# A change to a kernel

A Trainium2 kernel in raw Bass for eight cores. Each change is traced through the code before it is run; then its result is given, and at the end why.

## The inputs

From the reference program:

~~~python
D_MODEL = 1024
BATCH = 8
SEQ = 2048
DEPTH = 1
DEC_BATCH = 32
DEC_SEQ = 32
PAST_LEN = 4096
CHUNK = 64
D_CONV = D_MODEL
D_POOL = D_MODEL
CONV_W = 3
POOL_WINDOWS = (2, 4, 8, 16)
N_POOL_GROUPS = len(POOL_WINDOWS)
POOL_GW = D_POOL // N_POOL_GROUPS
POOL_HIST = max(POOL_WINDOWS) - 1
PLE_DIM = 256
N_IN_COLS = 4 * D_CONV + 2 * D_POOL + 2 * D_MODEL
EPS = 1e-6
kernel_name = "gated_conv_pool_streaming_encoder_step"
def setup_inputs(seed: int = 0) -> dict:
    key = jax.random.key(seed)
    ks = jax.random.split(key, 20)
    f32 = jnp.float32
    nrm = lambda k, shape, scale: jax.random.normal(k, shape, f32) * scale
    return {
        "x_prompt": nrm(ks[0], (BATCH, SEQ, D_MODEL), 1.0),
        "x_sample": nrm(ks[1], (DEC_BATCH, DEC_SEQ, D_MODEL), 1.0),
        "p_prompt": nrm(ks[2], (DEPTH, BATCH, SEQ, PLE_DIM), 1.0),
        "p_sample": nrm(ks[3], (DEPTH, DEC_BATCH, DEC_SEQ, PLE_DIM), 1.0),
        "cache_conv": nrm(ks[4], (DEPTH, DEC_BATCH, CONV_W - 1, D_CONV), 1.0),
        "state_pool": nrm(ks[5], (DEPTH, DEC_BATCH, POOL_HIST, D_POOL), 1.0),
        "g_pre": 1.0 + nrm(ks[6], (DEPTH, D_MODEL), 0.05),
        "w_in": nrm(ks[7], (DEPTH, D_MODEL, N_IN_COLS), D_MODEL ** -0.5),
        "conv_w": nrm(ks[8], (DEPTH, CONV_W, D_CONV), CONV_W ** -0.5),
        "conv_b": nrm(ks[9], (DEPTH, D_CONV), 0.02),
        "w_grp": nrm(ks[10], (DEPTH, N_POOL_GROUPS, POOL_GW, POOL_GW), POOL_GW ** -0.5),
        "pool_scale": 1.0 + nrm(ks[11], (DEPTH, D_POOL), 0.05),
        "w_a_out": nrm(ks[12], (DEPTH, D_CONV, D_MODEL), D_CONV ** -0.5),
        "w_b_out": nrm(ks[13], (DEPTH, D_POOL, D_MODEL), D_POOL ** -0.5),
        "w_o": nrm(ks[14], (DEPTH, D_MODEL, D_MODEL), D_MODEL ** -0.5),
        "g_post": 1.0 + nrm(ks[15], (DEPTH, D_MODEL), 0.05),
        "w_ple": nrm(ks[16], (DEPTH, PLE_DIM, D_MODEL), PLE_DIM ** -0.5),
        "w_pgate": nrm(ks[17], (DEPTH, D_MODEL, D_MODEL), D_MODEL ** -0.5),
    }
~~~

## The kernel

This version passes the check below. Parts that the changes do not touch are left out, as marked.

~~~python
from contextlib import ExitStack
import numpy as np
import concourse.bass as bass
import concourse.mybir as mybir
from concourse.bass_utils import run_bass_kernel_spmd
F32 = mybir.dt.float32
BF16 = mybir.dt.bfloat16
AF = mybir.ActivationFunctionType
ALU = mybir.AluOpType
ENGS = ('pe', 'act', 'dve', 'pool', 'sp')
N_CORES = 8
D = 1024
EPS = 1e-6
WINS = (2, 4, 8, 16)
S_XA, S_BA, S_CA, S_ZA, S_XB, S_ZB, S_GA, S_GB = range(8)
SECS = (S_XA, S_CA, S_BA, S_ZA, S_ZB)
LAT = 0.12
DMA_RATE = 0.30
DMA_LEAD = 1.3
SW_LEAD = 2.3
DMA_START = 2.6
DMA_TAIL = 0.7
MM = 0.2157
def mm_us(n):
    return n / 2400.0 + 0.0025
def act_us(n, ptrs=0):
    return 0.19 + n / 1200.0 + 0.09 * ptrs
def dve_us(n):
    return 0.16 + n / 960.0
def chain_us(n):
    return 0.31 + n / 960.0
def pool_us(n):
    return 0.25 + n * 0.00205
class Region:
    __slots__ = ('name', 'lastw', 'since')
    def __init__(self, name):
        self.name = name
        self.lastw = []
        self.since = []
class Slot:
    __slots__ = ('ap', 'gate', 'owner', 'past', 'name')
    def __init__(self, ap, name, gate=()):
        self.ap = ap
        self.name = name
        self.gate = list(gate)
        self.owner = None
        self.past = []
class Buf:
    __slots__ = ('pools', 'slot', 'left', 'every', 'reg')
    def __init__(self, pools, name):
        self.pools = pools
        self.slot = None
        self.left = 0
        self.every = []
        self.reg = Region(name)
    @property
    def ap(self):
        return self.slot.ap
class Op:
    __slots__ = ('eng', 'emit', 'dur', 'key', 'deps', 'opens', 'bufs', 'dma', 'sem', 'users', 'missing',
                 'ready', 'done', 'at', 'clk', 'know', 'waits', 'tag', 'seq', 'hold', 'out')
class Plan:
    def __init__(self):
        self.all = []
        self.now = 0.0
        self.seqs = {}
        self.filler = None
        self.filler_until = 0.0
    def op(self, eng, emit, dur, key, ins=(), outs=(), opens=(), dma=None, sem=None, after=(), tag='', seq=None, hold=0.0, out=False):
        o = Op()
        o.eng, o.emit, o.dur, o.key, o.dma, o.sem, o.tag = eng, emit, dur, key, dma, sem, tag
        o.opens = list(opens)
        o.users, o.missing, o.ready, o.done, o.at = [], 0, 0.0, None, None
# ... lines 74 to 108 left out
    def schedule(self):
        for o in self.all:
            for y in o.deps:
                y.users.append(o)
            o.missing = len(o.deps)
        ready = {e: [] for e in ENGS}
        free = {'pe': 1.3, 'act': 1.3, 'dve': 1.1, 'pool': 1.0, 'sp': 0.3}
        order = {e: [] for e in ENGS}
        rings = {'sp': [], 'act': [], 'pool': []}
        events = []
        left = len(self.all)
        now = 0.0
        dma_t = 0.0
        def arrive(o):
            ready[o.eng].append(o)
            ready[o.eng].sort(key=lambda z: z.key)
# ... lines 125 to 127 left out
        def finish(o, t):
# ... lines 129 to 135 left out
            for u in o.users:
                u.missing -= 1
                if u.missing == 0:
                    if u.hold:
                        events.append((now + u.hold, len(events), u, None))
                    else:
                        arrive(u)
        turn = {}
        def place(o):
            if o.seq is not None and o.seq[1] != turn.get(o.seq[0], 0):
                return False
            got = []
            for b in o.opens:
                if b.slot is not None:
                    continue
                pick = None
                for pool in b.pools:
                    for s in pool:
                        if s.owner is None and all(g.done is not None for g in s.gate):
                            if pick is None or (s.past[-1].at if s.past else -1.0) < (pick.past[-1].at if pick.past else -1.0):
                                pick = s
                    if pick is not None:
                        break
                if pick is None:
                    for b2, s in got:
                        s.owner = None
                        b2.slot = None
                    return False
                pick.owner = b
                b.slot = pick
                got.append((b, pick))
            for b, s in got:
                o.deps = o.deps + s.past + s.gate
                if o.dma is not None and o.sem is None:
                    o.sem = s.name
            if o.seq is not None:
                turn[o.seq[0]] = o.seq[1] + 1
            return True
        def ring_step(t):
            nonlocal dma_t
            while True:
                heads = [r for r in rings.values() if r and r[0][0] <= dma_t + 1e-9]
                nxt = [r[0][0] for r in rings.values() if r and r[0][0] > dma_t + 1e-9]
                if not heads:
                    if nxt and min(nxt) <= t:
                        dma_t = min(nxt)
                        continue
                    dma_t = t
                    return
                rate = DMA_RATE / len(heads)
                end = min([dma_t + r[0][1] / rate for r in heads] + nxt + [t])
                for r in heads:
                    r[0][1] -= rate * (end - dma_t)
                dma_t = end
                for r in heads:
                    if r[0][1] <= 1e-6:
                        o = r.pop(0)[2]
                        events.append((end + DMA_TAIL, len(events), o, False))
                if end >= t - 1e-12:
                    return
        def ring_next():
            heads = [r for r in rings.values() if r and r[0][0] <= dma_t + 1e-9]
            nxt = [r[0][0] for r in rings.values() if r and r[0][0] > dma_t + 1e-9]
            if heads:
                rate = DMA_RATE / len(heads)
                return min([dma_t + r[0][1] / rate for r in heads] + nxt)
            return min(nxt) if nxt else None
        while left:
            moved = True
            while moved:
                moved = False
                for e in ENGS:
                    if free[e] > now + 1e-9:
                        continue
                    for i, o in enumerate(ready[e][:40]):
                        if place(o):
                            ready[e].pop(i)
                            o.at = now
                            order[e].append(o)
                            free[e] = now + o.dur
                            if o.dma is None:
                                events.append((now + o.dur + LAT, len(events), o, True))
                            else:
                                rings[e].append([max(now + o.dur + (SW_LEAD if e == 'pool' else DMA_LEAD), DMA_START), o.dma, o])
                            left -= 1
                            moved = True
                            break
                    else:
                        if e == 'pe' and self.filler is not None and now < self.filler_until and self.filler_dep.done is not None:
                            o = self.op('pe', self.filler, 0.45 if now < 9.0 else 0.23, 1e6, after=[self.filler_dep], tag='fill')
                            self.all.pop()
                            o.at = now
                            order[e].append(o)
                            free[e] = now + o.dur
                            self.filler_buf.every.append(o)
                            events.append((now + o.dur + LAT, len(events), o, True))
                            moved = True
            times = [f for f in free.values() if f > now + 1e-9] + [ev[0] for ev in events if ev[0] > now + 1e-9]
            rn = ring_next()
            if rn is not None:
                times.append(max(rn, now + 1e-6))
            if not times:
                if left:
                    stuck = [(e, o.tag, o.key) for e in ENGS for o in ready[e][:6]]
                    raise RuntimeError(f"stuck at {now}: {stuck}")
                break
            now = min(times)
            ring_step(now)
            due = sorted([ev for ev in events if ev[0] <= now + 1e-9], key=lambda z: z[0:2])
# ... lines 245 to 253 left out
        every = [o for e in ENGS for o in order[e]]
        pos = {id(o): n for e in ENGS for n, o in enumerate(order[e])}
        every.sort(key=lambda o: (o.at, pos[id(o)]))
        cnt = {}
        known = {e: {} for e in ENGS}
        for o in every:
# ... lines 260 to 268 left out
            for v, y in sorted(ds.values(), key=lambda z: -z[1].at):
# ... lines 270 to 276 left out
                kn[c] = v
            if o.dma is None:
                c, inc = o.eng, 1
            else:
                c, inc = o.sem, 16
            cnt[c] = cnt.get(c, 0) + inc
            o.clk = (c, cnt[c])
            o.know = dict(kn)
        self.cnt = cnt
    def out_sems(self):
        last = {}
        for o in self.order['sp']:
            if o.out:
                last[o.sem] = o.at
        return sorted(last, key=last.get)
    def emit_all(self, nc, stack):
        sems = {c: stack.enter_context(nc.semaphore("s_" + c)) for c in self.cnt}
        block = stack.enter_context(nc.Block())
        names = {'pe': 'tensor', 'act': 'scalar', 'dve': 'vector', 'pool': 'gpsimd', 'sp': 'sync'}
        for eng in ENGS:
            def body(e, eng=eng):
                for o in self.order[eng]:
                    for c, v in o.waits:
                        e.wait_ge(sems[c], v)
                    sem = sems[o.clk[0]]
                    inc = 16 if o.dma is not None else 1
                    o.emit(e, lambda ins, sem=sem, inc=inc: ins.then_inc(sem, inc))
                if eng == 'sp':
                    for c in self.out_sems():
                        e.wait_ge(sems[c], self.cnt[c])
# ... lines 307 to 310 left out
def build_program():
    nc = bass.Bass("TRN2", target_bir_lowering=False)
    def din(name, shape):
        return nc.dram_tensor(name, shape, F32, kind="ExternalInput").ap()
    def dout(name, shape):
        return nc.dram_tensor(name, shape, F32, kind="ExternalOutput").ap()
# ... lines 317 to 332 left out
    wfold = nc.dram_tensor("wfold", [8 * 128, D], BF16, kind="Internal").ap()
    P = Plan()
    OP = P.op
    st = ExitStack()
    with st:
        def sb(name, shape, dt):
            return st.enter_context(nc.sbuf_tensor(name, shape, dt))
        def pool(name, n, shape, dt):
            return [Slot(sb(f"{name}{i}", shape, dt), f"{name}{i}") for i in range(n)]
# ... lines 342 to 368 left out
        def f32slots(t, n, name, gate=()):
            v = t[:].bitcast(F32)
            return [Slot(v[:, i * 1024:(i + 1) * 1024], f"{name}{i}", gate) for i in range(n)]
        banks = [Slot(st.enter_context(nc.psum_tensor(f"ps{b}", [128, 512], F32)), f"ps{b}") for b in range(8)]
# ... lines 373 to 375 left out
        p_wh = []
        p_hq = [Slot(t[:, jj, 0:1024], f"hq{n}{jj}") for n, t in enumerate((vT, qT)) for jj in (6, 7)]
        p_x = f32slots(wo_, 4, "xs") + f32slots(wpg_, 4, "xt")
        p_A = pool("tA", 3, [128, 512], F32)
# ... lines 380 to 389 left out
        R = {}
        def res(name):
            if name not in R:
                R[name] = Region(name)
            return R[name]
        def bank():
            return Buf([banks], "bank")
        idf = Buf([p_s], "idf")
        def f_idf(e, d):
            d(e.memset(idf.ap[:, 0:128], 1.0))
        OP('pool', f_idf, 0.2, -30.9, opens=[idf], tag='idf')
        def f_idf2(e, d):
            d(e.affine_select(out=idf.ap[:, 128:256], in_=idf.ap[:, 0:128], pattern=[[-1, 128]],
                              compare_op=ALU.is_equal, fill=0.0, base=0, channel_multiplier=1))
# ... lines 404 to 408 left out
        def f_c(e, d):
            e.memset(epsc[:], EPS)
            d(e.memset(mhalf[:], -0.5))
# ... lines 412 to 418 left out
        def warm(n):
            def f(e, d):
                ins = None
                for _ in range(n):
                    ins = e.matmul(wb.ap[:, 0:128], lhsT=ident_b[:], rhs=ident_b[:], start=True, stop=True)
                d(ins)
            return f
# ... lines 426 to 428 left out
        for half in range(2):
# ... lines 430 to 432 left out
            for b in range(2 if half == 0 else 3):
# ... lines 434 to 436 left out
                k.N = 128 if k.samp else 512
                k.rel = b * 512
                k.tok = 2048 if k.samp else half * 1024 + b * 512
                k.tiles = []
                for t in range(k.N // 128):
                    tl = Blk()
                    tl.blk = k
                    tl.rel = k.rel + t * 128
                    tl.row = k.tok + t * 128
                    tl.gi = tl.row // 128
                    k.tiles.append(tl)
                info.blocks.append(k)
            info.tiles = [t for k in info.blocks for t in k.tiles]
            halves.append(info)
        H1, H2 = halves
        def hreg(tl):
            return res(f"h_{tl.gi}")
        def areg(name, j, k):
            return res(f"{name}_{j}_{k.half}_{k.b}")
        T0 = 11.0
        PU = 6 * 8 * MM
        SU = 6 * 8 * mm_us(128)
# ... lines 459 to 466 left out
        def norm(tl, key, key_load, pe_tr, load_after=(), hbs=None, hold=0.0, loaded=None):
# ... lines 468 to 472 left out
            else:
                x = Buf([p_x], f"x{gi}")
                o = OP('sp', lambda e, d: d(e.dma_start(out=x.ap, in_=xd[tl.row:tl.row + 128, :])), 0.42, key_load, opens=[x], dma=0.524,
                       after=load_after, tag=f'ldx{gi}', seq='x' if gi < 8 else None)
            tl.load = o
# ... lines 478 to 483 left out
            for h in range(2):
# ... lines 485 to 488 left out
                norm_ops.append(o)
            hv = hT[half]
            if pe_tr:
                tb = bank()
                def f_tr(e, d):
                    ins = None
                    bv = tb.ap[:].bitcast(BF16)
                    for k in range(8):
                        ins = e.transpose(out=bv[:, k * 128:(k + 1) * 128], in_=hb.ap[:, k * 128:(k + 1) * 128], identity=ident_b[:])
                    d(ins)
                o = OP('pe', f_tr, 0.6, key + 0.5, ins=[hb, res("ident")], opens=[tb], tag=f'tr{gi}')
                tl.done_r = hreg(tl)
                OP('dve', lambda e, d: d(e.tensor_copy(out=hv[:, :, tl.rel:tl.rel + 128], in_=tb.ap[:].bitcast(BF16).rearrange("p (k c) -> p k c", k=8))),
                   0.7, key + 0.6, ins=[tb], outs=[hreg(tl)], tag=f'ev{gi}')
                if hbs is not None:
                    early_tr.append(o)
            else:
                o = OP('sp', lambda e, d: d(e.dma_start_transpose(out=hv[:, :, tl.rel:tl.rel + 128], in_=hb.ap[:])), 1.7, key + 0.5,
                       ins=[hb], outs=[hreg(tl)], dma=0.45, sem=f"htr{gi % 4}", tag=f'dtr{gi}')
                if hbs is not None:
                    early_tr.append(o)
        def blkw(t, b):
            return t[b * 128:(b + 1) * 128, :].rearrange("p (k c) -> p k c", k=8)
        def load_w(src, key, pools, name, after=(), rd=(), mb=0.524):
            w = Buf(pools, name)
            w_op = OP('pool', lambda e, d: d(e.dma_start(out=w.ap[:], in_=src)), 0.56, key, ins=list(rd), opens=[w], dma=mb, after=after, tag=name, seq='w')
            return w, w_op
        pe_hist = []
        def group(key, bk, N, parts, w, act, ins, opens, tag):
            def f(e, d):
                ins_ = None
                for kk in range(8):
                    ins_ = e.matmul(bk.ap[:, parts[0]:parts[1]], lhsT=w.ap[:, kk, :], rhs=act(kk), start=(kk == 0), stop=(kk == 7))
                d(ins_)
            o = OP('pe', f, 8 * mm_us(N), key, ins=ins, outs=([] if opens else [bk]), opens=([bk] if opens else []), tag=tag)
            pe_hist.append(o)
            return o
        def kview(ap, k):
            if k.samp:
                return ap[:, 0:128].rearrange("p (s c) -> p s c", s=4)
            return ap[:, 0:k.N]
        def tview(t, j, k):
            if k.samp:
                return t[:, j, k.rel:k.rel + 128].rearrange("p (s c) -> p s c", s=4)
            return t[:, j, k.rel:k.rel + k.N]
        def win(ap, k, off, lo, hi):
            if k.samp:
                return ap[:, 0:4 * (off + 32)].rearrange("p (s c) -> p s c", s=4)[:, :, lo:hi]
            return ap[:, lo:hi]
        def p1_groups(j, k, ws, key, tilewise, gs):
            N = k.N
            hv = hT[k.half]
            bks = [bank() for _ in gs]
            gops = []
            if tilewise:
                for n, tl in enumerate(k.tiles):
                    for i, g in enumerate(gs):
                        c0 = n * 128
                        go = group(key + 1.73 * max(i, n) + 0.1 * n + 0.01 * i, bks[i], 128, (c0, c0 + 128), ws[g],
                                   lambda kk, tl=tl: hv[:, kk, tl.rel:tl.rel + 128], [ws[g], hreg(tl)], n == 0, f'p1t_{j}_{k.b}_{g}_{n}')
                        gops.append(go)
            else:
                for i, g in enumerate(gs):
                    gops.append(group(key + 8 * mm_us(N) * i, bks[i], N, (0, N), ws[g], lambda kk: hv[:, kk, k.rel:k.rel + N],
                                      [ws[g]] + [hreg(t) for t in k.tiles], True, f'p1_{k.half}_{j}_{k.b}_{g}'))
            return bks, gops
        def p1_conv(j, k, ws, key, tilewise):
            N = k.N
            Es = 32 if k.samp else N
            (b_xa, b_ca, b_ba, b_za), gops = p1_groups(j, k, ws, key, tilewise, (0, 1, 2, 3))
            cw = lambda t: sml[:, j, t:t + 1]
            sm = res("sml")
            g8 = 8 * mm_us(N)
            ke = key + g8
            U = Buf([p_U], "U")
            tu = res(f"tu{j}")
            if k.samp:
                OP('dve', lambda e, d: d(e.tensor_copy(out=win(U.ap, k, 2, 0, 2), in_=hist[:, j, 0:8].rearrange("p (s c) -> p s c", s=4))),
                   0.16, ke, ins=[res("hist")], opens=[U], after=[gops[0]], tag='uin')
            else:
                OP('dve', lambda e, d: d(e.tensor_copy(out=U.ap[:, 0:2], in_=tails[:, j, 0:2])), 0.16, ke, ins=[tu], opens=[U], after=[gops[0]], tag='uin')
            xa = Buf([p_A], "xa")
            OP('act', lambda e, d: d(e.copy(out=kview(xa.ap, k), in_=kview(b_xa.ap, k))), act_us(N), ke + 0.01, ins=[b_xa], opens=[xa], tag='xa')
            OP('dve', lambda e, d: d(e.tensor_tensor(out=win(U.ap, k, 2, 2, 2 + Es), in0=kview(b_ca.ap, k), in1=kview(xa.ap, k), op=ALU.mult)),
               chain_us(N), ke + g8, ins=[b_ca, xa], outs=[U], tag='u')
            if k.samp:
                OP('dve', lambda e, d: d(e.tensor_copy(out=tails[:, j, 2:10].rearrange("p (s c) -> p s c", s=4), in_=win(U.ap, k, 2, 32, 34))),
                   0.2, ke + 6 * g8, ins=[U, res("tsu")], outs=[res(f"tsu{j}")], tag='uout')
            else:
                OP('dve', lambda e, d: d(e.tensor_copy(out=tails[:, j, 0:2], in_=U.ap[:, N:N + 2])), 0.16, ke + g8 + 0.01, ins=[U], outs=[tu], tag='uout')
            c = Buf([p_B], "c")
            cv = lambda: kview(c.ap, k)
            OP('act', lambda e, d: d(e.activation(out=cv(), in_=win(U.ap, k, 2, 2, 2 + Es), func=AF.Identity, bias=cw(3), scale=cw(2))),
               act_us(N, 2), ke + g8 + 0.02, ins=[U, sm], opens=[c], tag='c0')
            OP('dve', lambda e, d: d(e.scalar_tensor_tensor(out=cv(), in0=win(U.ap, k, 2, 1, 1 + Es), scalar=cw(1), in1=cv(), op0=ALU.mult, op1=ALU.add)),
               chain_us(N), ke + g8 + 0.03, ins=[U, sm, c], outs=[c], tag='c1')
            OP('dve', lambda e, d: d(e.scalar_tensor_tensor(out=cv(), in0=win(U.ap, k, 2, 0, Es), scalar=cw(0), in1=cv(), op0=ALU.mult, op1=ALU.add)),
               chain_us(N), ke + g8 + 0.04, ins=[U, sm, c], outs=[c], tag='c2')
            OP('dve', lambda e, d: d(e.tensor_tensor(out=cv(), in0=kview(b_ba.ap, k), in1=cv(), op=ALU.mult)),
               chain_us(N), ke + 2 * g8 + 0.05, ins=[b_ba, c], outs=[c], tag='c3')
            sz = Buf([p_sz], "sz")
            OP('act', lambda e, d: d(e.activation(out=kview(sz.ap, k), in_=kview(b_za.ap, k), func=AF.Silu)), act_us(N), ke + 3 * g8,
# ... lines 591 to 593 left out
        def p1_pool(j, k, ws, key):
            N = k.N
            Es = 32 if k.samp else N
            jp = j // 2
            W = WINS[jp]
            (b_xb, b_zb), gops = p1_groups(j, k, ws, key, False, (5, 4))
            g8 = 8 * mm_us(N)
            ke = key + g8
            X = Buf([p_X], "X")
# ... lines 603 to 608 left out
            E = 16 + Es
# ... lines 610 to 616 left out
            while w < W:
                nlo = lo + w
                nxt = Buf([p_s], "s")
                def f(e, d, cur=cur, nxt=nxt, nlo=nlo, w=w):
                    d(e.tensor_tensor(out=win(nxt.ap, k, 16, nlo, E), in0=win(cur.ap, k, 16, nlo, E), in1=win(cur.ap, k, 16, nlo - w, E - w), op=ALU.add))
                OP('pool', f, pool_us(N + 16), ke + 0.1 * w, ins=[cur], opens=[nxt], tag='ps')
                cur, lo, w = nxt, nlo, w * 2
            sw = cur
            first = k.half == 0 and k.b == 0
            if first:
                fx = Buf([p_sg], "fx")
                OP('dve', lambda e, d: d(e.tensor_tensor(out=fx.ap[:, 0:16], in0=sw.ap[:, 16:32], in1=invcnt[:, jp, :], op=ALU.mult)), 0.2,
                   ke + 1.79, ins=[sw, res("invcnt")], opens=[fx], tag='fx')
            OP('dve', lambda e, d: d(e.scalar_tensor_tensor(out=win(sw.ap, k, 16, 16, E), in0=win(sw.ap, k, 16, 16, E), scalar=1.0 / W,
                                                             in1=win(X.ap, k, 16, 16, E), op0=ALU.mult, op1=ALU.subtract)),
               dve_us(N), ke + 1.8, ins=[sw, X], outs=[sw], tag='q')
            if first:
                OP('dve', lambda e, d: d(e.tensor_tensor(out=sw.ap[:, 16:32], in0=fx.ap[:, 0:16], in1=X.ap[:, 16:32], op=ALU.subtract)), 0.2,
                   ke + 1.82, ins=[fx, X, sw], outs=[sw], tag='fx2')
            OP('dve', lambda e, d: d(e.scalar_tensor_tensor(out=tview(qT, j, k), in0=win(sw.ap, k, 16, 16, E), scalar=sml[:, j, 4:5], in1=kview(zb.ap, k),
                                                             op0=ALU.mult, op1=ALU.mult)),
               dve_us(N), ke + 1.9, ins=[sw, zb, res("sml")], outs=[areg("q", j, k)], after=early_tr if j >= 6 and k.half == 0 else (), tag='q2')
        def fold(jp, wt, key, pools):
            ws = []
            for c in range(2):
                w = Buf(pools, f"wf{jp}{c}")
                for hh in range(2):
                    bk = bank()
                    def f(e, d, bk=bk, c=c, hh=hh):
                        ins = None
                        for i in range(4):
                            kk = 4 * hh + i
                            for cb in range(2):
                                ins = e.matmul(bk.ap[:, i * 128:(i + 1) * 128], lhsT=wt[cb].ap[:, kk, :], rhs=wgrp[:, jp, cb, c * 128:(c + 1) * 128],
                                               start=(cb == 0), stop=(cb == 1))
                        d(ins)
                    OP('pe', f, 8 * mm_us(128), key + 0.45 * (2 * c + hh), ins=list(wt) + [res(f"wgrp{jp}")], opens=[bk], tag=f'fold{jp}')
                    OP('act' if hh else 'dve', (lambda e, d, bk=bk, hh=hh, w=w: d(e.copy(out=w.ap[:, 4 * hh:4 * hh + 4, :], in_=bk.ap[:].rearrange("p (k c) -> p k c", k=4)))) if hh else
                       (lambda e, d, bk=bk, hh=hh, w=w: d(e.tensor_copy(out=w.ap[:, 4 * hh:4 * hh + 4, :], in_=bk.ap[:].rearrange("p (k c) -> p k c", k=4)))),
                       act_us(512) if hh else dve_us(512), key + 0.45 * (2 * c + hh) + 0.5, ins=[bk], opens=([w] if hh == 0 else []), outs=([w] if hh else []), tag='foldev')
                j = 2 * jp + c
                OP('sp', lambda e, d, w=w, j=j: d(e.dma_start(out=wfold[j * 128:(j + 1) * 128, :].rearrange("p (k c) -> p k c", k=8), in_=w.ap[:])), 0.42, key + 4.0,
                   ins=[w], outs=[res(f"wfold{j}")], dma=0.26, sem=f"stwf{j % 2}", tag=f'stwf{j}')
                ws.append(w)
            return ws
        def hist_fold(key):
            bk = bank()
            OP('dve', lambda e, d: d(e.tensor_copy(out=hist16[:], in_=hist[:, :, 8:68])), 0.7, key - 1.0, ins=[res("hist")], outs=[res("hist16")], tag='hist16')
            def f(e, d):
                ins = None
                for j in range(8):
                    jp, c = j // 2, j % 2
                    for cb in range(2):
                        ins = e.matmul(bk.ap[:, j * 60:(j + 1) * 60], lhsT=wgrp[:, jp, cb, c * 128:(c + 1) * 128], rhs=hist16[:, 2 * jp + cb, :],
                                       start=(cb == 0), stop=(cb == 1))
                d(ins)
            OP('pe', f, 1.0, key, ins=[res("hist16")] + [res(f"wgrp{g}") for g in range(4)], opens=[bk], tag='histf')
            OP('dve', lambda e, d: d(e.tensor_copy(out=hist[:, :, 8:68], in_=bk.ap[:, 0:480].rearrange("p (j c) -> p j c", j=8))), 0.7, key + 1.0,
               ins=[bk, res("hist16")], outs=[res("histf")], tag='histev')
        def raw_xb(j, w, key):
            bk = bank()
            def f(e, d):
                ins = None
                for kk in range(8):
                    ins = e.matmul(bk.ap[:, 0:75].rearrange("p (s c) -> p s c", s=5), lhsT=w.ap[:, kk, :],
                                   rhs=hT[1][:, kk, 992:1152].rearrange("p (s c) -> p s c", s=5)[:, :, 17:32], start=(kk == 0), stop=(kk == 7))
                d(ins)
            OP('pe', f, 0.42, key, ins=[w] + [hreg(t) for t in H2.tiles[7:]], opens=[bk], tag=f'raw{j}')
            OP('dve', lambda e, d: d(e.tensor_copy(out=tails[:, j, 10:85], in_=bk.ap[:, 0:75])), 0.25, key + 2.0, ins=[bk, res("tsx")], outs=[res(f"tsx{j}")], tag='rawev')
        p2_last = [None]
        def p2_unit(j, k, ws, key, gate_m):
            N = k.N
            hv = hT[k.half]
            g8 = sum(8 * mm_us(kb.N) for kb in halves[k.half].blocks)
            key = key + sum(8 * mm_us(kb.N) for kb in halves[k.half].blocks[:k.b])
            bks = [bank() for _ in range(4)]
            srcs = [(lambda kk: hv[:, kk, k.rel:k.rel + N], [hreg(t) for t in k.tiles])] * 2 + [
                (lambda kk: vT[:, kk, k.rel:k.rel + N], [areg("v", jj, k) for jj in range(8)]),
                (lambda kk: qT[:, kk, k.rel:k.rel + N], [areg("q", jj, k) for jj in range(8)])]
            for g, (act, rr) in enumerate(srcs):
                o = group(key + g8 * g, bks[g], N, (0, N), ws[g], act, [ws[g]] + rr, True, f'p2_{k.half}_{j}_{k.b}_{g}')
                (k.p2h if g < 2 else k.p2v).append(o)
            ke = key + 8 * mm_us(N)
            tt = []
            for g in range(2):
                t = Buf([p_A if g == 0 else p_B], "t")
                tt.append(t)
                OP('act', lambda e, d, t=t, g=g: d(e.activation(out=t.ap[:, 0:N], in_=bks[g].ap[:, 0:N], func=AF.Tanh, scale=0.5)), act_us(N), ke + g8 * g,
                   ins=[bks[g]], opens=[t], tag='tanh')
            for g in range(2):
                OP('dve', lambda e, d, g=g: d(e.scalar_tensor_tensor(out=tt[g].ap[:, 0:N], in0=tt[g].ap[:, 0:N], scalar=1.0, in1=bks[2 + g].ap[:, 0:N],
                                                                    op0=ALU.add, op1=ALU.mult)),
                   chain_us(N), ke + g8 * (2 + g), ins=[tt[g], bks[2 + g]], outs=[tt[g]], tag='gate')
            OP('pool', lambda e, d: d(e.tensor_tensor(out=mT[:, j, k.rel:k.rel + N], in0=tt[0].ap[:, 0:N], in1=tt[1].ap[:, 0:N], op=ALU.add)),
               pool_us(N), ke + g8 * 3 + 0.8, ins=tt, outs=[areg("m", j, k)], after=gate_m, tag='m')
        def p3_tile(tl, key, bigx, big, step, pe_tr, last):
# ... lines 713 to 715 left out
            OP('pool', lambda e, d: d(e.dma_start(out=pT.ap[:], in_=pd[gi * 128:(gi + 1) * 128, :].rearrange("p (k c) -> p k c", k=2))), 0.56, key - 8.0,
               opens=[pT], dma=0.13, tag=f'ldp{gi}')
            x = Buf(bigx, "xr")
            OP('sp', lambda e, d: d(e.dma_start(out=x.ap, in_=xd[tl.row:tl.row + 128, :])), 0.42, key - 8.0, opens=[x], dma=0.524, tag=f'ldxr{gi}')
            ob = [bank(), bank()]
            hb = Buf([p_hb], "x1b")
            ow = Buf(big, "ow")
            for h in range(2):
                def f(e, d, h=h):
                    ins = None
                    for kk in range(8):
                        ins = e.matmul(ob[h].ap[:], lhsT=mT[:, kk, tl.rel:tl.rel + 128], rhs=wo[:, kk, h * 512:(h + 1) * 512], start=(kk == 0), stop=(kk == 7))
                    d(ins)
                OP('pe', f, 8 * MM, key + 0.1 * h, ins=[res(f"wo{n}") for n in range(8)] + [areg("m", jj, k) for jj in range(8)], opens=[ob[h]], tag=f'o{gi}')
# ... lines 730 to 750 left out
            if pe_tr:
                tb = bank()
                def f_tr(e, d):
                    ins = None
                    bv = tb.ap[:].bitcast(BF16)
                    for kk in range(8):
                        ins = e.transpose(out=bv[:, kk * 128:(kk + 1) * 128], in_=hb.ap[:, kk * 128:(kk + 1) * 128], identity=ident_b[:])
                    d(ins)
                OP('pe', f_tr, 0.6, key - 4.0, ins=[hb, res("ident")], opens=[tb], tag='x1tr')
                OP('dve', lambda e, d: d(e.tensor_copy(out=x1T.ap[:], in_=tb.ap[:].bitcast(BF16).rearrange("p (k c) -> p k c", k=8))), 0.7, key - 4.0,
                   ins=[tb], opens=[x1T], tag='x1ev')
            else:
                OP('sp', lambda e, d: d(e.dma_start_transpose(out=x1T.ap[:], in_=hb.ap[:])), 1.7, key + 5.0, ins=[hb], opens=[x1T], dma=0.45, tag=f'dtx{gi}')
            pieces = ((0, 256), (256, 512), (512, 768), (768, 896), (896, 1024)) if last else ((0, 512), (512, 1024))
            for h, (c0, c1) in enumerate(pieces):
                sl = slice(c0, c1)
                n = c1 - c0
                bg, be = bank(), bank()
                def f_g(e, d, bg=bg, sl=sl, n=n):
                    ins = None
                    for kk in range(8):
                        ins = e.matmul(bg.ap[:, 0:n], lhsT=x1T.ap[:, kk, :], rhs=wpg[:, kk, sl], start=(kk == 0), stop=(kk == 7))
                    d(ins)
                def f_e(e, d, be=be, sl=sl, n=n):
                    ins = None
                    for kk in range(2):
                        ins = e.matmul(be.ap[:, 0:n], lhsT=pT.ap[:, kk, :], rhs=wple[:, kk, sl], start=(kk == 0), stop=(kk == 1))
                    d(ins)
                og = []
# ... lines 780 to 791 left out
                OP(eng, lambda e, d, sl=sl, sg=sg, n=n: d(e.tensor_tensor(out=ow.ap[:, sl], in0=sg.ap[:, 0:n], in1=ow.ap[:, sl], op=ALU.add)),
                   (dve_us(n) if eng == 'dve' else pool_us(n)), ke + 0.8, ins=[sg, ow, owh[c0 // 512]], outs=[yr], tag='y')
                if last:
                    OP('sp', lambda e, d, sl=sl: d(e.dma_start(out=yd[tl.row:tl.row + 128, sl], in_=ow.ap[:, sl])), 0.42, ke + 1.0,
                       ins=[ow, yr], dma=0.00052 * n, sem=f"st{h}_{gi}", out=True, tag=f'sty{gi}')
            if not last:
                OP('sp', lambda e, d: d(e.dma_start(out=yd[tl.row:tl.row + 128, :], in_=ow.ap)), 0.42, key + step + 5.0, ins=[ow, owh[0], owh[1]], dma=0.524,
                   sem=f"st_{gi % 4}", out=True, tag=f'sty{gi}')
        x0 = Buf([p_x], "x0")
        x0_load = OP('sp', lambda e, d: d(e.dma_start(out=x0.ap, in_=xd[0:128, :])), 0.42, -39.5, opens=[x0], dma=0.524, tag='ldx0', seq='x')
        OP('sp', lambda e, d: d(e.dma_start(out=grow[0:1, :], in_=g_pre[0:1, :])), 0.4, -39.0, outs=[r_vreg], dma=0.02, sem="ld_g", tag='ldg', seq='x')
        gb = [bank(), bank()]
        for h in range(2):
            OP('pe', lambda e, d, h=h: d(e.matmul(gb[h].ap[:], lhsT=ones[:], rhs=grow[:, h * 512:(h + 1) * 512], start=True, stop=True)),
               1.7, -30.0 + h, ins=[res("ones"), r_vreg], opens=[gb[h]], tag='gbc_mm')
            OP('dve', lambda e, d, h=h: d(e.tensor_copy(out=gbc[:, h * 512:(h + 1) * 512], in_=gb[h].ap[:])), dve_us(512), -29.0 + h,
               ins=[gb[h]], outs=[res(f"gbc{h}")], tag='gbc_cp')
        for n, tl in enumerate(H1.tiles[:4]):
            norm(tl, -20.0 + n, -38.0 + n + (1.0 if n else -1.5), True, loaded=(x0, x0_load) if n == 0 else None)
        def f_t0(e, d):
            e.memset(ptail[:], 0.0)
            d(e.memset(tails[:], 0.0))
        OP('pool', f_t0, 0.85, -18.0, after=[H1.tiles[1].pow], outs=[res(f"tu{j}") for j in range(8)] + [res(f"tx{j}") for j in range(8)] + [res("tsu"), res("tsx")], tag='tails0')
        def f_inv(e, d):
            ins = None
            for g, W in enumerate(WINS):
                ins = e.memset(invcnt[:, g, W - 1:16], 1.0 / W)
                for t in range(W - 1):
                    ins = e.memset(invcnt[:, g, t:t + 1], 1.0 / (t + 1))
            d(ins)
        OP('pool', f_inv, 1.1, 8.0, after=[H1.tiles[2].pow], outs=[res("invcnt")], tag='invcnt')
        OP('sp', lambda e, d: d(e.dma_start(out=sml[:], in_=sm5.rearrange("p (j c) -> p j c", j=8))), 0.4, -33.0, outs=[res("sml")], dma=0.3, sem="ld_sml", tag='ldsml', seq='x')
        OP('dve', lambda e, d: d(e.tensor_copy(out=stats[:, 16, 1:2], in_=wb.ap[:, 0:1])), 0.2, -10.5, ins=[wb, H1.tiles[3].done_r], outs=[res("warm_out")], tag='warm_out')
        wins = {}
        w_ops = {}
        def load_secs(half, j, key, pools, secs, after=()):
            ws = wins.setdefault((half, 1, j), [None] * 6)
            for g in secs:
                ws[g], w_ops[(half, j, g)] = load_w(blkw(w_in, SECS[g] * 8 + j), key + 1.5 * g, pools, f'w{half}{j}{g}', after)
        def load_wt(jp, key, pools):
            wt = []
            for cb in range(2):
                w, o = load_w(w_xbt[(2 * jp + cb) * 128:(2 * jp + cb + 1) * 128, :].rearrange("p (k c) -> p k c", k=8), key + 0.1 * cb, pools, f't{jp}{cb}')
                wt.append(w)
            o = OP('pool', lambda e, d: d(e.dma_start(out=wgrp[:, jp, :, :], in_=w_grp[jp * 256:(jp + 1) * 256, :].rearrange("(k p) c -> p k c", k=2))), 0.6,
                   key + 0.3, outs=[res(f"wgrp{jp}")], dma=0.26, sem=f"ld_wgrp{jp}", tag='ldwgrp', seq='w')
            return wt
        def load_p2(half, j, key, pools):
            ws = []
            for g, src in enumerate((blkw(w_in, S_GA * 8 + j), blkw(w_in, S_GB * 8 + j), blkw(w_a_out, j), blkw(w_b_out, j))):
                w, o = load_w(src, key + 1.5 * g, pools, f'v{half}{j}{g}')
                ws.append(w)
            wins[(half, 2, j)] = ws
            return o
        FU = 4 * 8 * mm_us(128)
        G8 = 8 * MM
        def h2_norms(j, kj):
            for n in {2: (), 3: (0, 1), 4: (2, 3), 5: (4, 5), 6: (6, 7), 7: (8,)}[j]:
                norm(H2.tiles[n], kj + 5.0 + 8.0 * (n % 2), kj - 10.0 + 8.0 * (n % 2), False, load_after=[w_ops[(0, j, 4)]], hold=4.0)
        load_secs(0, 0, -32.0, [p_w, p_wm], (0, 1, 2, 3))
        load_secs(0, 1, -22.0, [p_w, p_wm], (0, 1, 2, 3), [H1.tiles[0].pow])
        for n, tl in enumerate(H1.tiles[4:]):
            norm(tl, -10.0 + n, -32.0 + n, True, hbs=[p_hq])
        wt = load_wt(0, -14.0, [p_w, p_wm])
# ... lines 856 to 867 left out
        for jp in range(1, 4):
# ... lines 869 to 875 left out
            for j in (2 * jp, 2 * jp + 1):
                kj = kp + FU + (j % 2) * 2 * PU
                wins[(0, 1, j)][5] = wf[j % 2]
                if j == 4:
                    OP('sp', lambda e, d: d(e.dma_start(out=hist[:], in_=smh.rearrange("p (j c) -> p j c", j=8))), 0.4, 60.0, outs=[res("hist")], dma=0.3,
                       sem="ld_hist", tag='ldhist', after=[w_ops[(0, 3, 4)]])
                for k in H1.blocks:
                    p1_conv(j, k, wins[(0, 1, j)], kj + k.b * PU, False)
# ... lines 884 to 892 left out
        for name, dst, src, nk in (("wo", wo, w_o, 8), ("wpg", wpg, w_pgate, 8)):
            for kk in range(nk):
                rl.append((name, dst, src, kk))
        p2_done = []
        for j in range(8):
            kj = T_P2[0] + j * 2 * 4 * 8 * MM
            w_last = load_p2(0, j, kj - 30.0, [p_w])
            for name, dst, src, kk in rl[2 * j:2 * j + 2]:
                OP('pool', lambda e, d, dst=dst, src=src, kk=kk: d(e.dma_start(out=dst[:, kk, :], in_=src[kk * 128:(kk + 1) * 128, :])), 0.57, kj - 5.0,
                   outs=[res(f"{name}{kk}")], dma=0.524, sem=f"ld_{name}{kk}", after=norm_done + (p2_done[-1:] if j > 1 else []), tag=f'{name}{kk}')
            if j == 1:
                OP('pool', lambda e, d: d(e.dma_start(out=wple[:], in_=w_ple.rearrange("(k p) c -> p k c", k=2))), 0.8, kj, outs=[res("wple")], dma=1.05, sem="ld_wple", after=[w_last], tag='ldwple')
                OP('dve', lambda e, d: d(e.tensor_scalar(out=wple[:], in0=wple[:], scalar1=0.5, scalar2=None, op0=ALU.mult)), 0.7, kj + 10.0,
                   ins=[res("wple")], outs=[res("wple")], tag='wple2')
            if j == 2:
                OP('sp', lambda e, d: d(e.dma_start(out=gbc[:], in_=g_post[0:1, :].partition_broadcast(128))), 0.42, kj, outs=[res("gbc0"), res("gbc1"), res("gpost")], dma=0.5,
                   sem="ld_gpost", after=norm_done, tag='ldgpost')
                OP('dve', lambda e, d: d(e.tensor_scalar(out=gbc[:], in0=gbc[:], scalar1=0.5, scalar2=None, op0=ALU.mult)), 0.7, kj + 10.0,
                   ins=[res("gpost")], outs=[res("gpost")], tag='gpost2')
# ... lines 912 to 919 left out
        for j in range(8):
            kj = T_P1[1] + j * per_j
            load_secs(1, j, kj - 25.0, [p_wh, p_w], (0, 1, 2, 3, 4))
            w, o = load_w(wfold[j * 128:(j + 1) * 128, :].rearrange("p (k c) -> p k c", k=8), kj - 20.0, [p_wh, p_w], f'wx{j}', rd=[res(f"wfold{j}")], mb=0.26)
            wins[(1, 1, j)][5] = w
            w_raw, o = load_w(blkw(w_in, S_XB * 8 + j), kj - 19.0, [p_wh, p_w], f'wr{j}')
            tl = H1.tiles[j]
            p3_tile(tl, kj + 4.0, [p_big[:1]], [p_big[1:]], 12.0, False, False)
            for k in H2.blocks:
# ... lines 929 to 931 left out
        for j in range(8):
# ... lines 933 to 936 left out
            if j == 1:
                OP('sp', lambda e, d: d(e.dma_start(out=std, in_=tails[:].rearrange("p j c -> p (j c)"))), 0.42, kj + 5.0,
                   ins=[res(f"tu{n}") for n in range(8)] + [res(f"tsu{n}") for n in range(8)] + [res(f"tsx{n}") for n in range(8)],
                   dma=0.35, sem="st_tails", out=True, tag='sttails')
        gateV = [o for k in H2.blocks for o in k.p2v]
        p_big2 = f32slots(vT_, 4, "bv", gate=gateV) + f32slots(qT_, 4, "bq", gate=gateV)
        for n, tl in enumerate(H2.tiles):
# ... lines 944 to 947 left out
_NC_CACHE = {}
# ... lines 949 to 982 left out
~~~

## The check

Each version is built for the chip and then run in the instruction-level simulator with its race detector on. The run must end, and the outputs must be finite and agree with the reference within bounds. A version can fail by a data race, a semaphore race, a deadlock, NaN or inf, wrong values, a read of memory that it has not written, or a refusal by the build. The simulator fills memory that was never written with NaN and refuses most reads of bytes that still belong to an earlier tile.

## Change 1, to the kernel above

~~~diff
--- before.py
+++ after.py
@@ -15,12 +15,14 @@
 S_XA, S_BA, S_CA, S_ZA, S_XB, S_ZB, S_GA, S_GB = range(8)
 SECS = (S_XA, S_CA, S_BA, S_ZA, S_ZB)
 LAT = 0.12
-DMA_RATE = 0.30
+DMA_RATE = ((0.0, 0.36), (4.4, 0.20), (7.0, 0.33), (46.0, 0.30))
 DMA_LEAD = 1.3
 SW_LEAD = 2.3
 DMA_START = 2.6
 DMA_TAIL = 0.7
 MM = 0.2157
+def dma_rate(t):
+    return [r for t0, r in DMA_RATE if t0 <= t + 1e-9][-1]
 def mm_us(n):
     return n / 2400.0 + 0.0025
 def act_us(n, ptrs=0):
@@ -182,8 +184,8 @@
                         continue
                     dma_t = t
                     return
-                rate = DMA_RATE / len(heads)
-                end = min([dma_t + r[0][1] / rate for r in heads] + nxt + [t])
+                rate = dma_rate(dma_t) / len(heads)
+                end = min([dma_t + r[0][1] / rate for r in heads] + nxt + [t] + [t0 for t0, _ in DMA_RATE if t0 > dma_t + 1e-9])
                 for r in heads:
                     r[0][1] -= rate * (end - dma_t)
                 dma_t = end
@@ -197,8 +199,8 @@
             heads = [r for r in rings.values() if r and r[0][0] <= dma_t + 1e-9]
             nxt = [r[0][0] for r in rings.values() if r and r[0][0] > dma_t + 1e-9]
             if heads:
-                rate = DMA_RATE / len(heads)
-                return min([dma_t + r[0][1] / rate for r in heads] + nxt)
+                rate = dma_rate(dma_t) / len(heads)
+                return min([dma_t + r[0][1] / rate for r in heads] + nxt + [t0 for t0, _ in DMA_RATE if t0 > dma_t + 1e-9])
             return min(nxt) if nxt else None
         while left:
             moved = True
@@ -541,11 +543,13 @@
             bks = [bank() for _ in gs]
             gops = []
             if tilewise:
-                for n, tl in enumerate(k.tiles):
+                starts = (0, 1, 2) if k.b else (0, 1, 2, 3)
+                for n in starts:
+                    end = min([c for c in starts if c > n] + [4])
                     for i, g in enumerate(gs):
-                        c0 = n * 128
-                        go = group(key + 1.73 * max(i, n) + 0.1 * n + 0.01 * i, bks[i], 128, (c0, c0 + 128), ws[g],
-                                   lambda kk, tl=tl: hv[:, kk, tl.rel:tl.rel + 128], [ws[g], hreg(tl)], n == 0, f'p1t_{j}_{k.b}_{g}_{n}')
+                        c0, c1 = n * 128, end * 128
+                        go = group(key + 1.73 * max(i, n) + 0.1 * n + 0.01 * i, bks[i], c1 - c0, (c0, c1), ws[g],
+                                   lambda kk, c0=c0, c1=c1: hv[:, kk, k.rel + c0:k.rel + c1], [ws[g]] + [hreg(t) for t in k.tiles[n:end]], n == 0, f'p1t_{j}_{k.b}_{g}_{n}')
                         gops.append(go)
             else:
                 for i, g in enumerate(gs):
~~~

### Trace

1. The diff, hunk by hunk.
- Hunk 1: `DMA_RATE` becomes a table of (start time, rate), and `dma_rate(t)` is added. It touches only the planner's model of time.
- Hunk 2: `ring_step` uses `dma_rate(dma_t)` and also ends a step at the next breakpoint. It alters modelled DMA finish times, hence `o.at`, queue order, slot picks and semaphore counts.
- Hunk 3: `ring_next` gets the same rate and breakpoints. It touches the list `times` of the main loop.
- Hunk 4: the tilewise branch of `p1_groups` loops over `starts`; for `k.b` nonzero, tiles 2 and 3 merge into one group of 256 columns. It touches the PSUM banks `bks[i]`, reads of `hT[k.half]`, regions `h_{gi}`, the list `gops`, and the count of semaphore `s_pe`.

2. `dma_rate`. Can the list be empty? `dma_t` starts at 0.0, and `t0 <= t + 1e-9` holds for the entry (0.0, 0.36). Values: t=2.6 gives 0.36, t=4.4 gives 0.20, t=7.0 gives 0.33, t=50 gives 0.30. Every rate is positive, so the division `r[0][1] / rate` is defined. Both printed uses of the scalar `DMA_RATE` are replaced.

3. `ring_step`. Can the loop stall at a breakpoint? Take one head of 0.524 starting at `DMA_START` 2.6: it ends at 2.6 + 0.524/0.36 = 4.056, below 4.4, so it is popped and its event lands at 4.756. Take a head of 0.524 from 4.2 with t=5.0: `end` = min(5.66, 5.0, 4.4, 7.0, 46.0) = 4.4. The remainder is 0.524 − 0.072 = 0.452 and `dma_t = 4.4`. The test `end >= t - 1e-12` fails, so the loop turns again. Now `t0 > dma_t + 1e-9` excludes 4.4, the rate is 0.20, and `end` = min(6.66, 5.0, 7.0, 46.0) = 5.0, which returns. After 46.0 the extra list is empty and the code equals the old one. If `dma_t` sits within 1e-9 below a breakpoint, the filter drops it and `dma_rate` already takes the new rate, so both tolerances agree.

4. `ring_next`. It may now return 4.4, 7.0 or 46.0. The main loop appends `max(rn, now + 1e-6)`, so time advances, and an extra wake-up with nothing due costs one turn. Breakpoints are returned only under `if heads:`, so they do not disturb the ending `if not times`.

5. Does the new schedule lose an ordering? Waits do not come from modelled times. `place` adds `o.deps = o.deps + s.past + s.gate` whenever a slot is taken, an op becomes ready only when `u.missing == 0`, and `emit_all` issues `e.wait_ge(sems[c], v)` for each entry of `o.waits`. A slot is picked only if `s.owner is None`. The bodies of `op`, `finish` and the derivation of the waits are partly left out.

6. Deadlock? An op is placed only after its dependencies finished in the model, so each dependency has an earlier `at`. Each queue is emitted in `at` order, so every wait points backwards in one total order and no cycle forms at run time. At plan time, `stuck at` is raised if slots run out with nothing in flight. Tilewise groups hold four banks of eight: `opens` is `n == 0`, one per `i`, before and after. The merge removes ops and takes no further slot. A hold-and-wait over banks under the new timing cannot be computed from the printed lines; it stays a possibility and would appear as a build error.

7. Shared DMA semaphores. The Trainium skill, "DMA: Bandwidth & Descriptors", warns that two DMAs in flight on one semaphore can fill each other's count. Slot-named semaphores (`o.sem = s.name`) are safe: the next DMA into a slot depends on `s.past`. The shared names are `htr{gi % 4}`, `stwf{j % 2}` and `st_{gi % 4}`. For `htr`, `h2_norms` issues two tiles per j, so equal residues (n=0 and 4, 4 and 8) lie two j apart, keys about 2 × 2 × PU = 41 µs apart. `stwf0` is shared by j=0, 2, 4, 6, from jp=1 on one fold per jp, about 41 µs apart. `st_` repeats every four tiles. The rate change moves times by a few µs, mostly before 46 µs. Whether a chain of dependencies orders these pairs rests on the left-out lines 260 to 276; the diff neither renames nor adds any of these DMAs.

8. Hunk 4 for `k.b == 0`. `starts = (0, 1, 2, 3)`. n=0: end = min(1,2,3,4) = 1, columns 0:128. n=2: end 3, columns 256:384. n=3: end = min([4]) = 4, columns 384:512. The read is `k.rel + c0 : k.rel + c1`, and `tl.rel = k.rel + t * 128` shows it equals the old slice. `k.tiles[n:end]` is the single tile n. Nothing changes here.

9. Hunk 4 for `k.b == 1`, `k.rel = 512`. n=0: end 1, bank 0:128, hT 512:640. n=1: end 2, bank 128:256, hT 640:768. n=2: end 4, bank 256:512, hT 768:1024, N=256, `ins` holding `hreg` of tiles 2 and 3 (gi 6 and 7 in half 0). The union covers 0:512 with no gap or overlap, so `xa`, `u`, `c3` and the Silu read only written columns. The writers of hT 768:1024 are the `ev{gi}` copies with `outs=[hreg(tl)]`, both named in `ins`. The lambda binds `c0=c0, c1=c1` as defaults; `hv` and `k` are fixed per call.

10. Legality of the wide matmul. Output `bk.ap[:, 256:512]` is 256 fp32, bytes 1024 to 2048 of one bank; `rhs` is 128 × 256 contiguous and `lhsT` is `w.ap[:, kk, :]`. The Trainium skill, "PSUM — Partial Sum Buffer", limits one output to one bank of 512 fp32, which holds.

11. Accumulation bits. The same skill page says a first matmul clears the bits of the whole bank but not the data. Each group emits its eight matmuls inside one `f`, from `start=(kk == 0)` to `stop=(kk == 7)`, so no other group enters between them. The group at 256:512 clears bits over 0:256 only after those sums are complete, and no later matmul adds there. Evacuation follows the last writer through `outs=[bk]` and `ins=[b_xa]`.

12. The sample block. With `k.samp`, N=128 and one tile, `starts = (0, 1, 2)` would slice beyond the tile. The old tilewise loop handled any tile count, so the callers matter. The printed calls pass `False` (`p1_conv(..., False)`, `p1_groups(..., False, (5, 4))`). The tilewise calls sit in left-out lines; only half 0 has no sample block, and the key form 1.73 × max(i, n) points to start-up, when weights and tiles arrive one by one. No printed line passes `True` for the sample block.

13. `gops` shrinks from 16 to 12 for `k.b == 1`; the printed use is `gops[0]`, unchanged. `pe_hist` loses four entries per such call; its readers are not printed. The `s_pe` counts are recomputed by `cnt[c] = cnt.get(c, 0) + inc`.

14. Weighing. No fault is certain. Possible ones, in the order met: a planner `stuck` error under new timing (step 6), then a shared DMA semaphore overlap (step 7). The riskiest new access is the read of hT 768:1024 in one group, closed by `[hreg(t) for t in k.tiles[n:end]]`. The forecast is a pass.

Verdict before the run: it passes the check (chance of passing: 85 in 100).

### Result

The version failed with a semaphore race.

~~~text
SemaphoreRace: SP (I-8617) increments semaphore 132:s_stwf1 from 16 to 32 and is not ordered after Pool (I-7777)'s wait for it >= 16, which can be met by SP (I-8609) (incremented it to 16) and also by this update: on hardware the wait may pass after either.
~~~

## Trying a fix

The message names two SP updates of `s_stwf1`: I-8609 brings it to 16, I-8617 from 16 to 32, while Pool's I-7777 waits for 16. In `fold`, `sem=f"stwf{j % 2}"` gives the stores of j=1 and j=3 one semaphore; 16 and 32 are its first two counts. The store of j=3 depends on its own `w` and `wfold3`, not on completion of the store of j=1. Pool's waiter either refills the stored slot or reads `wfold1`. Nothing orders the second update after that wait or after the first update; the likely earlier accidental chain went with the new `DMA_RATE` table or merged groups. A repair can order the stores or separate their counts. Separate names leave the planned order alone. `htr{gi % 4}` and `st_{gi % 4}` share the same way, so they are separated too.

~~~diff
--- before.py
+++ after.py
@@ -507,5 +507,5 @@
             else:
                 o = OP('sp', lambda e, d: d(e.dma_start_transpose(out=hv[:, :, tl.rel:tl.rel + 128], in_=hb.ap[:])), 1.7, key + 0.5,
-                       ins=[hb], outs=[hreg(tl)], dma=0.45, sem=f"htr{gi % 4}", tag=f'dtr{gi}')
+                       ins=[hb], outs=[hreg(tl)], dma=0.45, sem=f"htr{gi}", tag=f'dtr{gi}')
                 if hbs is not None:
                     early_tr.append(o)
@@ -661,5 +661,5 @@
                 j = 2 * jp + c
                 OP('sp', lambda e, d, w=w, j=j: d(e.dma_start(out=wfold[j * 128:(j + 1) * 128, :].rearrange("p (k c) -> p k c", k=8), in_=w.ap[:])), 0.42, key + 4.0,
-                   ins=[w], outs=[res(f"wfold{j}")], dma=0.26, sem=f"stwf{j % 2}", tag=f'stwf{j}')
+                   ins=[w], outs=[res(f"wfold{j}")], dma=0.26, sem=f"stwf{j}", tag=f'stwf{j}')
                 ws.append(w)
             return ws
@@ -801,5 +801,5 @@
             if not last:
                 OP('sp', lambda e, d: d(e.dma_start(out=yd[tl.row:tl.row + 128, :], in_=ow.ap)), 0.42, key + step + 5.0, ins=[ow, owh[0], owh[1]], dma=0.524,
-                   sem=f"st_{gi % 4}", out=True, tag=f'sty{gi}')
+                   sem=f"st_{gi}", out=True, tag=f'sty{gi}')
         x0 = Buf([p_x], "x0")
         x0_load = OP('sp', lambda e, d: d(e.dma_start(out=x0.ap, in_=xd[0:128, :])), 0.42, -39.5, opens=[x0], dma=0.524, tag='ldx0', seq='x')
~~~

Each of these semaphores now gets one increment of 16, so no later store or transpose can meet another's wait. The names do not enter slot choice or queue order, and `out_sems` still waits for every output store. The new cost is at most 6 more `stwf`, 5 more `htr` and about 12 more `st_` semaphores; the total cannot be counted from the printed lines. A second race in a left-out line is the other risk. A pass is likely. Chance of passing: 85 in 100.

The patched version passed the check.

The run confirms that the reported race is gone and that the semaphores did not run out; the patched version was not run on a chip. Separate `stwf{j}` names cure the fault: 16 now has one source, no dependency is added, and change 1 stays whole. The patch gives up only more semaphores. Neither the `htr{gi}` nor the `st_{gi}` hunk is proven necessary. The lost chain is a guess at left-out lines, and no run tells whether the rate table or the merged groups lost it.

## Why change 1 failed

The message reports a later increment that is not ordered after a wait which it could meet. Such an increment is safe if it is ordered after that wait, or after the increments which that wait counted; here neither order holds. The shared name stands in the passing kernel as well. There a chance order likely protected it.

The Trainium skill, "DMA: Bandwidth & Descriptors", says that two DMAs in flight on one semaphore can fill each other's count, and that sharing a queue does not order their completion. Harm on a chip needs both stores in flight together, which the printed code does not settle.

The trace in hindsight. Step 7 named `stwf{j % 2}` and tested the wrong thing: "one fold per jp, about 41 µs apart" and "The rate change moves times by a few µs". It measured modelled time between increments, which is no ordering, and never listed the waiters.

The step then closed on "the diff neither renames nor adds any of these DMAs". Step 5 had noted that waits do not come from modelled times, and step 1 that hunk 2 alters queue order and slot picks, which is all that a chance order rests on. Step 14 listed this risk second, in the order met, and the verdict still gave 85 in 100.

The arithmetic of steps 3, 8, 9 and 13 recounts correctly; 4 × PU is 41.4, without `FU`. No `stuck at` error occurred. The patched version also separates the other shared names of step 7, `htr{gi % 4}` and `st_{gi % 4}`; no run reported a race on either.

To carry over. When a change alters the timing model of a planner that derives queue order and slot picks, list the waiters of every DMA semaphore that several DMAs share, and find the dependency that puts each later increment after each earlier wait, or after the increments which that wait counts. Distance in modelled time is not such a dependency.
